# A change to a kernel

A Trainium2 kernel in Tile. Each change is traced through the code before it is run; then its result is given, and at the end why.

## The inputs

From the reference program:

~~~python
D_MODEL = 1024
BATCH = 1
SEQ = 256
DEPTH = 2
N_MIXERS = 2
N_POOL_LAYERS = (DEPTH + 1) // 2
N_ATTN_LAYERS = DEPTH // 2
ALPHA = (2.0 * DEPTH) ** 0.25
BETA = (8.0 * DEPTH) ** -0.25
LN_EPS = 1e-5
POOL_WINDOWS = (2, 4, 8, 16)
N_GROUPS = len(POOL_WINDOWS)
GROUP_W = D_MODEL // N_GROUPS
HEAD_DIM = 64
N_HEADS = D_MODEL // (2 * HEAD_DIM)
V_DIM = 2 * HEAD_DIM
D_ATTN = N_HEADS * V_DIM
Q_BLOCK = 128
NUM_BUCKETS = 32
MAX_EXACT = NUM_BUCKETS // 2
MAX_DISTANCE = 128
D_FF = ((int(math.ceil(8 * D_MODEL / 3)) + 255) // 256) * 256
DEPTH_2 = 1
N_HEADS_A = 8
N_HEADS_B = 8
D_A = N_HEADS_A * HEAD_DIM
D_B = N_HEADS_B * HEAD_DIM
N_IDX_HEADS = 8
IDX_DIM = 64
D_RNN = 512
N_RNN_BLOCKS = 8
RNN_BLOCK = D_RNN // N_RNN_BLOCKS
CONV_WIDTH = 4
LRU_C = 8.0
D_FF_2 = 4 * D_MODEL
MOBA_BLOCK = 256
MOBA_TOPK = 3
DSA_MAX_TOPK = 256
N_BUCKETS = 32
N_BRANCHES = 3
N_ATTN_HEADS = N_HEADS_A + N_HEADS_B
EPS = 1e-6
NEG = -1e30
D_IN = sum(IN_SPLITS)
_drawn_inputs = setup_inputs
def setup_inputs(seed=0):
    out = dict(first_inputs(seed))
    for name, value in second_inputs(seed + 1).items():
        if name != "x":
            out[name + "_2"] = value
    return out
def setup_inputs(seed=0):
    import zlib
    import numpy as np
    out = dict(_drawn_inputs(seed))
    spreads = {}
    factors = {'pool_scale': 4.373, 'subln_g': 5.042, 'b_r_2': 8.0, 'b_i_2': 6.576}
    for name, (base, spread) in spreads.items():
        noise = np.random.default_rng([zlib.crc32(name.encode()), seed]).standard_normal(out[name].shape)
        drawn = base * np.exp(spread * noise) if base else spread * noise
        out[name] = __import__('jax').numpy.asarray(drawn.astype(out[name].dtype))
    for name, factor in factors.items():
        out[name] = (out[name] * factor).astype(out[name].dtype)
    return out
~~~

## The kernel

This version passes the check below. Parts that the changes do not touch are left out, as marked.

~~~python
import math
from contextlib import ExitStack
import numpy as np
import concourse.bass as bass
import concourse.tile as tile
from concourse import mybir
from concourse.masks import make_identity
from concourse._compat import with_exitstack
F32 = mybir.dt.float32
F32R = mybir.dt.float32r
AF = mybir.ActivationFunctionType
ALU = mybir.AluOpType
PSUM = bass.MemoryType.PSUM
P = 128
D = 1024
T = 256
KT = D // P
D_FF = 2816
D_FF_2 = 4096
ALPHA = 4.0 ** 0.25
LN_EPS = 1e-5
EPS = 1e-6
LAMBDA_INIT = 0.8 - 0.6 * math.exp(-0.3)
NEG = -1e30
MARK = -3e38
IDX_SCALE = (8 ** -0.5) * (64 ** -0.5)
GELU_C = math.sqrt(2.0 / math.pi)
WINDOWS = (2, 4, 8, 16)
NREL = 383
W_BUFS = 4
RAW_BUFS = 5
QA, KA, VA, QB, KB, VB, QI, KI, XC, YC, GT = 0, 512, 1024, 1536, 2048, 2560, 3072, 3584, 3656, 4168, 4680
class Stream:
    def __init__(self, nc, pool, units):
        self.nc, self.pool, self.units = nc, pool, units
        self.raw, self.w, self.done = {}, {}, set()
        self.n_dma = self.n_split = self.n_used = 0
    def advance(self, n_dma=None, n_split=None):
        n_dma = 2 * len(self.units) if n_dma is None else n_dma
        n_split = len(self.units) if n_split is None else n_split
        while True:
            if self.n_dma < n_dma and self.n_dma < 2 * self.n_split + RAW_BUFS:
                i = self.n_dma
                src, (n, f) = self.units[i // 2]
                raw = self.pool.tile([P, n // 2, f], F32, tag="raw", name=f"raw{i}", bufs=RAW_BUFS)
# ... lines 46 to 50 left out
            if i < min(self.n_dma // 2, n_split) and (i < W_BUFS or self._free(i)):
                n, f = self.units[i][1]
                wh = self.pool.tile([P, n, f], F32R, tag="wh", name=f"wh{i}", bufs=W_BUFS)
                wl = self.pool.tile([P, n, f], F32R, tag="wl", name=f"wl{i}", bufs=W_BUFS)
                for h in range(2):
                    c = slice(h * (n // 2), (h + 1) * (n // 2))
                    raw = self.raw.pop(2 * i + h)
                    self.nc.scalar.copy(wh[:, c], raw)
                    self.nc.vector.tensor_sub(wl[:, c], raw, wh[:, c].bitcast(F32))
                self.w[i] = (wh, wl)
# ... lines 61 to 63 left out
    def _free(self, i):
        return len(self.done) > i - W_BUFS
    def take(self, n=1):
        out = []
        for _ in range(n):
            i = self.n_used
            assert i in self.w, f"unit {i} not loaded"
            out.append((i,) + self.w[i])
            self.n_used += 1
        return out
    def release(self, *us):
        for u in us:
            self.done.add(u[0])
        self.advance()
class Side:
    def __init__(self):
        self.active = []
    def add(self, gen, delay=0, after=(), first=False):
        self.active.insert(0 if first else len(self.active), [delay, gen, after])
        return gen
    def running(self, gens):
        return any(g in gens for _, g, _ in self.active)
    def tick(self):
        for e in list(self.active):
            if self.running(e[2]):
                continue
            if e[0]:
                e[0] -= 1
            elif next(e[1], self) is self:
                self.active.remove(e)
    def drain(self, *gens):
        while self.active if not gens else self.running(gens):
            self.tick()
@with_exitstack
def model_kernel(ctx: ExitStack, tc: tile.TileContext, a: dict, out: bass.AP, stop=None):
    nc = tc.nc
    sb = ctx.enter_context(tc.tile_pool(name="sb", bufs=1))
    ps = ctx.enter_context(tc.tile_pool(name="ps", bufs=1, space=PSUM))
    dr = ctx.enter_context(tc.tile_pool(name="dr", bufs=1, space=bass.MemoryType.DRAM))
    ctx.enter_context(tc.manual_schedule())
    uid = [0]
    BANKS = {"acc": 4, "mm": 2, "tr": 2}
    BUFS = {"rn": 6, "at": 8, "qk": 6, "gt": 4, "hh": 7, "hl": 7, "sm": 24, "bc": 4}
    def nm(s):
        uid[0] += 1
        return f"{s}_{uid[0]}"
    def bank(tag):
        return ps.tile([P, 512], F32, tag=tag, name=nm(tag), bufs=BANKS[tag])
    def gen(tag="rn", shape=(512,), dt=F32):
        return sb.tile([P] + list(shape), dt, tag=tag, name=nm(tag), bufs=BUFS[tag])
    def small(n):
        return gen("sm", (n,))
    def flat(t_):
        return t_.rearrange("p a b -> p (a b)")
    def pair(b):
        return b.rearrange("p (j c) -> p j c", j=2)
    side = Side()
    xs = [sb.tile([P, D], F32, name=f"x{t}") for t in range(2)]
    x2 = a["x"][0]
    band = [gen("qk", (4, P)) for _ in range(2)]
    tail = gen("qk", (4, 16))[0:16]
    x_tail = [gen("qk")[0:16] for _ in range(2)]
    load = nc.sync.dma_start
    load(xs[0][:, 0:512], x2[0:P, 0:512])
    load(band[0], a["c_band"][:, :, 0:P])
    load(xs[0][:, 512:D], x2[0:P, 512:D])
    def bcast(src, n=D):
        t_ = gen("bc", (n,))
        load(t_, bass.AP(src.tensor, src.offset, [[0, P], [1, n]]))
        return t_
    units = []
    def u_cols(w, c0, n=256):
        units.append((w.rearrange("(k p) f -> p k f", p=P)[:, :, c0:c0 + n], [w.shape[0] // P, n]))
    def u_rows(w, r0):
        units.append((w[r0:r0 + 256].rearrange("(k p) f -> p k f", p=P), [2, D]))
    def u_ffn(mats, down, n_a):
        nch = down.shape[0] // 256
        for c in range(nch):
            for m in mats:
                u_cols(m, c * 256)
            if c == n_a:
                for j in range(n_a):
                    u_rows(down, j * 256)
            elif c > n_a:
                u_rows(down, (c - 1) * 256)
        u_rows(down, (nch - 1) * 256)
# ... lines 150 to 154 left out
        u_cols(a["w_qkv"][0], 1024 + j * 256)
    u_cols(a["w_qkv"][0], 2048 + 768)
    for j in range(4):
        u_rows(a["w_o"][0], j * 256)
    u_ffn([a["w_gate"][1], a["w_up"][1]], a["w_down"][1], 2)
    w_in = a["w_in_2"][0]
    for c0 in (VA, VA + 256, VB, VB + 256):
        u_cols(w_in, c0)
    u_cols(w_in, KI, 72)
    for c0 in (QI, QI + 256, QA, KA, QA + 256, KA + 256, XC, YC, XC + 256, YC + 256, QB, KB, QB + 256, KB + 256):
        u_cols(w_in, c0)
    branches = (a["w_pa_2"][0], a["w_pb_2"][0], a["w_pc_2"][0])
    def u_gate(i, j):
        u_cols(w_in, GT + i * D + j * 256)
    def u_branch(i, j):
        u_cols(branches[i], j * 256)
    for i in (0, 2):
        for j in range(2):
            u_gate(i, j)
            u_branch(i, j)
    u_gate(1, 0)
    u_gate(1, 1)
    for j in range(4):
        if j > 1:
            for i in (0, 2):
                u_gate(i, j)
                u_branch(i, j)
            u_gate(1, j)
        u_branch(1, j)
        if j:
            u_rows(a["w_o_2"][0], (j - 1) * 256)
    u_rows(a["w_o_2"][0], 3 * 256)
    u_ffn([a["w_up_2"][0]], a["w_down_2"][0], 4)
    st = Stream(nc, sb, units)
    pw_raw = [sb.tile([P, 4, 256], F32, tag="raw", name=f"pw{h}", bufs=RAW_BUFS) for h in range(2)]
    pscale = bcast(a["pool_scale"][0])
# ... lines 191 to 194 left out
    load(tail, a["c_band"][112:P, :, P:144])
    for h in range(2):
        load(x_tail[h], x2[112:P, h * 512:(h + 1) * 512])
    ln_gb = bcast(a["ln_mix_g"][0]), bcast(a["ln_mix_b"][0])
    st.advance(3, 0)
    ident = sb.tile([P, P], F32, name="ident")
    make_identity(nc, ident)
    mhalf = sb.tile([P, 1], F32, name="mhalf")
    nc.gpsimd.memset(mhalf, -0.5)
    XTh = sb.tile([P, KT, T], F32R, name="XTh")
    XTl = sb.tile([P, KT, T], F32R, name="XTl")
    def split_from(src, h, l, scale=None):
        if scale is None:
            nc.scalar.copy(h, src)
            nc.vector.tensor_sub(l, src, h.bitcast(F32))
        else:
            nc.scalar.activation(h, src, AF.Copy if isinstance(scale, float) else AF.Identity, scale=scale)
            nc.vector.scalar_tensor_tensor(l, src, scale, h.bitcast(F32), op0=ALU.mult, op1=ALU.subtract)
    def mm3(o, lh, ll, rh, rl, first, last):
        nc.tensor.matmul(o, lhsT=lh, rhs=rh, start=first, stop=False)
        nc.tensor.matmul(o, lhsT=lh, rhs=rl, start=False, stop=False)
        nc.tensor.matmul(o, lhsT=ll, rhs=rh, start=False, stop=last)
    def proj_a(o, t, u):
        _, wh, wl = u
        s = slice(t * P, (t + 1) * P)
        for k in range(KT):
            mm3(o, XTh[:, k, s], XTl[:, k, s], wh[:, k], wl[:, k], k == 0, k == KT - 1)
    def proj_b(u, xT=None, n=256):
        _, wh, wl = u
        b = bank("mm")
        o = pair(b)
        nk = wh.shape[1]
        for j in range((n + P - 1) // P):
            m = min(P, n - j * P)
            c = slice(j * P, j * P + m)
            for k in range(nk):
                x_h, x_l = (XTh[:, k], XTl[:, k]) if xT is None else (xT[k // 2][0][:, k % 2], xT[k // 2][1][:, k % 2])
                mm3(o[:m, j], wh[:, k, c], wl[:, k, c], x_h, x_l, k == 0, k == nk - 1)
            if xT is None or j:
                side.tick()
        return b
    def down(acc, t, parts, first, last, halves=(0, 1)):
        s = slice(t * P, (t + 1) * P)
        for h in halves:
            c = slice(h * 512, (h + 1) * 512)
            for i, ((hh, hl), (_, wh, wl)) in enumerate(parts):
                for k in range(2):
                    mm3(acc[t][h], hh[:, k, s], hl[:, k, s], wh[:, k, c], wl[:, k, c],
                        first and i == 0 and k == 0, last and i == len(parts) - 1 and k == 1)
        if len(halves) == 2:
            side.tick()
    def accs():
        return [[bank("acc") for _ in range(2)] for _ in range(2)]
    def hidden():
        return gen("hh", (2, 256), F32R), gen("hl", (2, 256), F32R)
    def rsqrt(v, eps=None):
        n = v.shape[-1]
        if eps is not None:
            r = small(n)
            nc.vector.tensor_scalar_add(r, v, eps)
            v = r
        r2 = small(n)
        nc.gpsimd.tensor_tensor(r2, v, mhalf.to_broadcast([P, n]) if n > 1 else mhalf, ALU.pow)
        return r2
    HALF = (slice(0, 512), slice(512, 1024))
    def x_transposed(src, t, h):
        b = bank("tr")
        for k in range(4):
            nc.tensor.transpose(b[:, k * P:(k + 1) * P], src[:, k * P:(k + 1) * P], ident)
        s = slice(t * P, (t + 1) * P)
        split_from(b.rearrange("p (k c) -> p k c", k=4), XTh[:, 4 * h:4 * h + 4, s], XTl[:, 4 * h:4 * h + 4, s])
    def residual(t, acc, alpha, sums=None, squares=None):
        x = xs[t]
        for h, c in enumerate(HALF):
            if alpha is None:
                nc.vector.tensor_add(x[:, c], x[:, c], acc[h])
            else:
                nc.vector.scalar_tensor_tensor(x[:, c], x[:, c], alpha, acc[h], op0=ALU.mult, op1=ALU.add,
                                               accum_out=sums[:, h:h + 1])
            if squares is not None:
                square(x[:, c], squares[:, h:h + 1])
    def square(x, acc_col, bias=0.0):
        nc.scalar.activation(gen(), x, AF.Square, bias=bias, scale=1.0 / 32.0, accum_out=acc_col)
    def ln(t, acc, g, b):
# ... lines 279 to 293 left out
    def rms_apply(t, ss, g):
        v = small(1)
        nc.vector.tensor_scalar(v, ss[:, 0:1], ss[:, 1:2], EPS, op0=ALU.add, op1=ALU.add)
        rstd = rsqrt(v)
        y = [gen(), gen()]
        for h, c in enumerate(HALF):
            nc.vector.scalar_tensor_tensor(y[h], xs[t][:, c], rstd, g[:, c], op0=ALU.mult, op1=ALU.mult)
        return y
    def end_ln(t, acc, gb):
        ln(t, acc[t], *gb)
        yield
        for h, c in enumerate(HALF):
            x_transposed(xs[t][:, c], t, h)
    def end_ln_rms(t, acc, gb, g):
        ss = small(2)
        ln(t, acc[t], *gb)
        for h, c in enumerate(HALF):
            square(xs[t][:, c], ss[:, h:h + 1])
        y = rms_apply(t, ss, g)
        yield
        for h in range(2):
            x_transposed(y[h], t, h)
    def end_rms(t, acc, g):
        ss = small(2)
        residual(t, acc[t], None, squares=ss)
        y = rms_apply(t, ss, g)
        yield
        for h in range(2):
            x_transposed(y[h], t, h)
    def end_out(t, acc, g):
        ss = small(2)
        residual(t, acc[t], None, squares=ss)
        y = rms_apply(t, ss, g)
        for h, c in enumerate(HALF):
            nc.sync.dma_start(out[0][t * P:(t + 1) * P, c], y[h])
        yield
# ... lines 330 to 352 left out
        def transposed(mid, cs, t):
            tb = bank("tr")
            for i in range(2 * len(cs)):
                nc.tensor.transpose(tb[:, i * P:(i + 1) * P], mid[:, i * P:(i + 1) * P], ident)
            s = slice(t * P, (t + 1) * P)
            for i, c in enumerate(cs):
                split_from(tb[:, i * 256:(i + 1) * 256].rearrange("p (k c) -> p k c", k=2),
                           hT[c][0][:, :, s], hT[c][1][:, :, s])
# ... lines 361 to 403 left out
        def post_a(b):
            s, m = gen(shape=(256,)), gen(shape=(256,))
            nc.scalar.activation(s, b[:, 0:256], AF.Silu)
            nc.vector.tensor_mul(m, s, b[:, 256:512])
            return m
        def gate_b(b):
            s = gen()
            nc.scalar.activation(s, b, AF.Silu)
            return s
        def post_b(s, b):
            nc.vector.tensor_mul(s, s, b)
            return s
        return ffn(2, D_FF // 256, 2, post_a, gate_b, post_b, end, pending, aside=aside)
    R0 = dr.tile([24, NREL], F32, name="R0")
    Rd = dr.tile([24, P, NREL], F32, name="Rd")
    Rd_ap = Rd[:]
    nlam = sb.tile([P, 1], F32, name="nlam")
    sg = sb.tile([P, 1], F32, name="sg")
# ... lines 422 to 424 left out
    def load_small():
        load(tbl[0:32, 0:8], a["rel_table"])
        load(tbl[0:32, 8:24], a["rel_bias_2"])
        nc.gpsimd.memset(tbl[32:33, :], NEG)
        load(oh, a["c_onehot"])
        lp = a["lam_p"][0]
        load(lamb, bass.AP(lp.tensor, lp.offset, [[0, P], [1, 256]]))
        load(sg, a["subln_g"].rearrange("a v -> v a"))
    def position_bias():
        rb = bank("tr")
        nc.tensor.matmul(rb[:24, :NREL], lhsT=tbl, rhs=oh, start=True, stop=True)
        R = gen("gt", (NREL,))[:24]
# ... lines 437 to 447 left out
    def spread_bias(h0):
        load(Rd[h0:h0 + 4], R0[h0:h0 + 4][:, None, :].to_broadcast([4, P, NREL]))
    def load_bias(h0):
        bt = sb.tile([P, 4, T], F32, tag="bias", name=nm("bias"), bufs=2)
        load(bt, bass.AP(Rd_ap.tensor, Rd_ap.offset + h0 * P * NREL + 127, [[NREL - 1, P], [P * NREL, 4], [1, T]]))
        return bt
    pw = sb.tile([P, 8, 256], F32R, tag="wh", name="pw", bufs=W_BUFS).bitcast(F32)
# ... lines 455 to 478 left out
    def end_pool(t, pb):
        ln(t, pb, *ln_gb)
        yield
        for h, c in enumerate(HALF):
            x_transposed(xs[t][:, c], t, h)
# ... lines 484 to 492 left out
    def dump():
        next(pending, None)
        for t in range(2):
            nc.sync.dma_start(out[0][t * P:(t + 1) * P], xs[t])
# ... lines 497 to 499 left out
    def load_ln(g, b):
        gb1.append((bcast(g), bcast(b)))
    pending = swiglu(lambda t, acc: end_ln(t, acc, gb1[-1]), pending, {
        2: load_small, 3: lambda: load_ln(a["ln_ffn_g"][0], a["ln_ffn_b"][0]), 4: position_bias,
        5: lambda: spread_bias(0), 6: lambda: spread_bias(4)})
    if stop == "ffn0":
        return dump()
    def v_proj(v, n, pending):
        us = st.take(n)
        for t in range(2):
            if t:
                next(pending, None)
            for j0 in range(0, n, 2):
                b = bank("mm")
                js = range(j0, min(j0 + 2, n))
                for j in js:
                    proj_a(b[:, (j - j0) * 256:(j - j0 + 1) * 256], t, us[j])
                    if t:
                        st.release(us[j])
                nc.scalar.copy(v[t][:, j0 * 256:js[-1] * 256 + 256], b[:, 0:256 * len(js)])
    def v_last(v):
        u = st.take()[0]
        b = bank("mm")
        for t in range(2):
            proj_a(b[:, t * 256:(t + 1) * 256], t, u)
            if t:
                for i in range(2):
                    nc.scalar.copy(v[i][:, 768:1024], b[:, i * 256:(i + 1) * 256])
            side.tick()
        st.release(u)
    def proj_t():
        u = st.take()[0]
        b = proj_b(u)
        o = gen("qk", (2, 256))
        nc.scalar.copy(flat(o), b)
        st.release(u)
        return o
    SPAN = (slice(0, P), slice(P, 3 * P))
    def softmax_start(qT, kT, j, bias_of):
        bs = [bank("acc") for _ in range(2)]
        for t in range(2):
            for c in range(2):
                r = slice(c * 64, (c + 1) * 64)
                nc.tensor.matmul(bs[c][:, SPAN[t]], lhsT=qT[r, j, t * P:(t + 1) * P], rhs=kT[r, j, 0:P * (t + 1)],
                                 start=True, stop=True)
        nmx, sm = small(4), small(4)
        s = [gen("at", (384,)), gen("at", (384,))]
        for t in range(2):
            for c in range(2):
                i = 2 * t + c
                nc.vector.tensor_tensor_reduce(s[c][:, SPAN[t]], bs[c][:, SPAN[t]], bias_of(c, t), scale=-0.125,
                                               scalar=3e38, op0=ALU.add, op1=ALU.min, accum_out=nmx[:, i:i + 1])
            for c in range(2):
                i = 2 * t + c
                nc.scalar.activation(s[c][:, SPAN[t]], s[c][:, SPAN[t]], AF.Exp, bias=nmx[:, i:i + 1], scale=-1.0,
                                     accum_out=sm[:, i:i + 1])
        return s, sm
    def transpose3(src):
        tb = bank("tr")
        for k in range(3):
            nc.tensor.transpose(tb[:, k * P:(k + 1) * P], src[:, k * P:(k + 1) * P], ident)
        o = gen("at", (384,))
        nc.scalar.copy(o, tb[:, 0:384])
        return o
    def diff_head(qT, kT, j, head, hT, v, bias):
        (p0, p1), sm = softmax_start(qT, kT, j, lambda c, t: bias[head // 4][:, head % 4, P - t * P:T])
        yield
        rc, nr = small(4), small(2)
        nc.vector.reciprocal(rc, sm)
        nc.vector.tensor_scalar_mul(nr, rc.rearrange("p (t c) -> p c t", c=2)[:, 1], nlam)
        for t in range(2):
            nc.vector.tensor_scalar_mul(p0[:, SPAN[t]], p0[:, SPAN[t]], rc[:, 2 * t:2 * t + 1])
            nc.vector.scalar_tensor_tensor(p0[:, SPAN[t]], p1[:, SPAN[t]], nr[:, t:t + 1], p0[:, SPAN[t]],
                                           op0=ALU.mult, op1=ALU.add)
        yield
        aT = transpose3(p0)
        yield
        ob = bank("acc")
        vc = slice(head * P, (head + 1) * P)
        nc.tensor.matmul(ob[:, 0:P], lhsT=aT[:, 0:P], rhs=v[0][:, vc], start=True, stop=True)
        nc.tensor.matmul(ob[:, P:2 * P], lhsT=aT[:, P:2 * P], rhs=v[0][:, vc], start=True, stop=False)
        nc.tensor.matmul(ob[:, P:2 * P], lhsT=aT[:, 2 * P:3 * P], rhs=v[1][:, vc], start=False, stop=True)
        ss, ms = small(2), small(2)
        o = gen("at", (256,))
        for t in range(2):
            nc.scalar.activation(o[:, t * P:(t + 1) * P], ob[:, t * P:(t + 1) * P], AF.Square, accum_out=ss[:, t:t + 1])
        yield
        nc.vector.tensor_scalar(ms, ss, 1.0 / 128.0, LN_EPS, op0=ALU.mult, op1=ALU.add)
        rstd = rsqrt(ms)
        for t in range(2):
            c = slice(t * P, (t + 1) * P)
            nc.vector.tensor_scalar_mul(o[:, c], ob[:, c], rstd[:, t:t + 1])
        yield
        tb = bank("tr")
        for t in range(2):
            c = slice(t * P, (t + 1) * P)
            nc.tensor.transpose(tb[:, c], o[:, c], ident)
        split_from(tb[:, 0:256], hT[0][:, j], hT[1][:, j], sg)
    bias = [load_bias(0), load_bias(4)]
    v = [gen("bc", (D,)) for _ in range(2)]
    v_proj(v, 3, pending)
    hts = []
    heads = []
    for j in range(4):
        qT, kT = proj_t(), proj_t()
        hts.append(hidden())
        for i in range(2):
            heads.append(side.add(diff_head(qT, kT, i, 2 * j + i, hts[j], v, bias), 2 * i if j < 3 else i))
    v_last(v)
    gb = bcast(a["ln_mix_g"][1]), bcast(a["ln_mix_b"][1])
    parts = list(zip(hts, st.take(4)))
    acc = [[bank("mm"), bank("mm")], None]
    for j in range(2):
        down(acc, 0, parts[j:j + 1], j == 0, False)
    side.drain(*heads[:6])
    down(acc, 0, parts[2:3], False, False)
    side.drain()
    acc[1] = [bank("acc"), bank("acc")]
    down(acc, 1, parts[:1], True, False)
    st.release(parts[0][1])
    pending = finish_layer(acc, lambda t, acc: end_ln(t, acc, gb), parts[3:], parts[1:])
    if stop == "attn":
        return dump()
    cw = sb.tile([P, 4, 4], F32, name="cw")
    par = sb.tile([P, 4, 4], F32, name="par")
    nbri = sb.tile([P, 2, 4], F32, name="nbri")
    sp8 = sb.tile([P, 3, 4], F32, name="sp8")
    def load_rnn():
        def vec4(w):
            return w.rearrange("(c p) -> p c", p=P)
        for i in range(4):
            load(cw[:, i], vec4(a["conv_w_2"][0, i]))
        for i, n_ in enumerate(("conv_b_2", "b_r_2", "b_i_2", "lru_lambda_2")):
            load(par[:, i], vec4(a[n_][0]))
    def rnn_params():
        nc.vector.tensor_scalar_mul(nbri, par[:, 1:3], -1.0)
        lam = par[:, 3]
        nl, ab, e, z, z2, ser = (small(4) for _ in range(6))
        nc.vector.tensor_scalar_mul(nl, lam, -1.0)
        nc.vector.tensor_tensor(ab, lam, nl, ALU.min)
        nc.scalar.activation(e, ab, AF.Exp)
        nc.vector.tensor_scalar_add(z, e, 2.0)
        nc.vector.reciprocal(z, z)
        nc.vector.tensor_mul(z, z, e)
        nc.vector.tensor_mul(z2, z, z)
        nc.vector.tensor_scalar(ser, z2, 1.0 / 17.0, 1.0 / 15.0, op0=ALU.mult, op1=ALU.add)
        for d in (13, 11, 9, 7, 5, 3, 1):
            nc.vector.tensor_mul(ser, ser, z2)
            nc.vector.tensor_scalar_add(ser, ser, 1.0 / d)
        nc.vector.tensor_mul(ser, ser, z)
        nc.vector.tensor_scalar(nl, nl, 0.0, None, op0=ALU.max)
        nc.vector.scalar_tensor_tensor(sp8[:, 0], ser, 2.0, nl, op0=ALU.mult, op1=ALU.add)
        nc.vector.tensor_scalar_mul(sp8[:, 1], sp8[:, 0], -8.0)
        nc.vector.tensor_scalar_mul(sp8[:, 2], sp8[:, 0], -16.0)
        nc.vector.tensor_scalar_mul(sp8[:, 0], sp8[:, 0], 8.0)
    rg = []
    pending = swiglu(lambda t, acc: end_ln_rms(t, acc, gb1[-1], rg[0]), pending, {
        2: load_rnn, 3: lambda: load_ln(a["ln_ffn_g"][1], a["ln_ffn_b"][1]),
        4: lambda: rg.append(bcast(a["norm_mix_g_2"][0])), 5: lambda: spread_bias(8), 6: lambda: spread_bias(12),
        7: lambda: spread_bias(16), 8: lambda: spread_bias(20), 9: rnn_params})
    if stop == "ffn1":
        return dump()
    bias_a = [load_bias(8), load_bias(12)]
    v = [gen("bc", (D,)) for _ in range(2)]
    v_proj(v, 4, pending)
    wri = gen("bc", (2, 4, P))
    nc.gpsimd.memset(wri, 0.0)
    for i, n_ in enumerate(("w_r_2", "w_i_2")):
        w = a[n_][0].rearrange("(c two) p d -> two p c d", two=2)
        for q in range(2):
            load(wri[q * 64:(q + 1) * 64, i, :, q * 64:(q + 1) * 64], w[q])
    u = st.take()[0]
    kb_ = proj_b(u, n=72)
    kwT = gen("at", (T,))
    kiT = gen("at", (T,))
    nc.scalar.copy(kwT[:72], kb_[:72, 0:T])
    nc.scalar.copy(kiT[0:64], kb_[:64, 0:T])
    load(kiT[64:128], kwT[0:64])
    st.release(u)
    qiT = [proj_t(), proj_t()]
    wi = sb.tile([P, 2, 8], F32, name="wi")
    wks = [sb.tile([P, P * (t + 1)], F32, name=f"wk{t}") for t in range(2)]
    def indexer():
        tb = bank("tr")
        for t in range(2):
            nc.tensor.transpose(tb[:, t * P:t * P + 72], kwT[:72, t * P:(t + 1) * P], ident[:72, :72])
        for t in range(2):
            nc.vector.tensor_copy(wi[:, t], tb[:, t * P + 64:t * P + 72])
        yield
        for t in range(2):
            nk = P * (t + 1)
            sc = gen("at", (T,))[:, 0:nk]
            for hp in range(4):
                sv = [bank("acc")[:, 0:nk] for _ in range(2)]
                rl = [gen("at", (T,))[:, 0:nk] for _ in range(2)]
                qv = qiT[hp // 2]
                for c in range(2):
                    r = slice(c * 64, (c + 1) * 64)
                    nc.tensor.matmul(sv[c], lhsT=qv[r, hp % 2, t * P:(t + 1) * P], rhs=kiT[r, 0:nk],
                                     start=True, stop=True)
                for c in range(2):
                    nc.scalar.activation(rl[c], sv[c], AF.Relu)
                    w = wi[:, t, 2 * hp + c:2 * hp + c + 1]
                    if hp == 0 and c == 0:
                        nc.vector.tensor_scalar_mul(sc, rl[c], w)
                    else:
                        nc.vector.scalar_tensor_tensor(sc, rl[c], w, sc, op0=ALU.mult, op1=ALU.add)
                if hp % 2:
                    yield
            nc.vector.tensor_scalar_mul(sc, sc, IDX_SCALE)
            nc.gpsimd.affine_select(wks[t], sc, pattern=[[-1, nk]], compare_op=ALU.is_ge, fill=NEG, base=t * P,
                                    channel_multiplier=1)
    bias0 = []
    bias_b = {}
    def select_keys():
        for t in range(2):
            wk = wks[t]
            for r in range(8):
                m8 = small(8)
                nc.vector.max(m8, wk)
                nc.vector.match_replace(wk, m8, wk, MARK)
                if r % 4 == 3 or (t and r % 2):
                    yield
            nc.vector.tensor_scalar(wk, wk, MARK, 8.0 * NEG, op0=ALU.not_equal, op1=ALU.mult)
    def mask_bias(j):
        bias_b[j] = load_bias(16 + 4 * j)
        if not j:
            bias0.append(gen("bc", (8, P)))
        yield
        yield
        nc.vector.tensor_tensor(bias0[0][:, 4 * j:4 * j + 4], bias_b[j][:, :, P:T],
                                wks[0][:, None, :].to_broadcast([P, 4, P]), ALU.add)
        yield
        nc.vector.tensor_tensor(bias_b[j], bias_b[j], wks[1][:, None, :].to_broadcast([P, 4, T]), ALU.add)
    ycT = [hidden(), hidden()]
    def recurrent(j, xr, y):
        xc, rg_, ig, tt, av = (gen(shape=(2, T)) for _ in range(5))
        for i in range(2):
            c = 2 * j + i
            xp = xr[:, i]
            nc.vector.tensor_scalar(xc[:, i], xp, cw[:, 3, c:c + 1], par[:, 0, c:c + 1], op0=ALU.mult, op1=ALU.add)
            for w in range(1, 4):
                nc.vector.scalar_tensor_tensor(xc[:, i, w:], xp[:, :T - w], cw[:, 3 - w, c:c + 1], xc[:, i, w:],
                                               op0=ALU.mult, op1=ALU.add)
            yield
        gbk = [bank("tr"), bank("tr")]
        for gi, dst in enumerate((rg_, ig)):
            for i in range(2):
                c = 2 * j + i
                nc.tensor.matmul(gbk[gi][:, i * T:(i + 1) * T], lhsT=wri[:, gi, c], rhs=xc[:, i], start=True, stop=True)
                nc.scalar.activation(dst[:, i], gbk[gi][:, i * T:(i + 1) * T], AF.Exp, bias=nbri[:, gi, c:c + 1],
                                     scale=-1.0)
        yield
        for dst in (rg_, ig):
            nc.vector.tensor_scalar(dst, dst, 1.0, 1e18, op0=ALU.add, op1=ALU.min)
        nc.vector.tensor_mul(tt, rg_, ig)
        nc.vector.reciprocal(tt[:, 0], tt[:, 0])
        yield
        nc.vector.reciprocal(tt[:, 1], tt[:, 1])
        nc.vector.tensor_mul(av, tt, rg_)
        yield
        nc.vector.tensor_mul(rg_, tt, ig)
        nc.vector.tensor_mul(ig, av, xc)
        for i in range(2):
            c = 2 * j + i
            nc.scalar.activation(tt[:, i], rg_[:, i], AF.Tanh, scale=sp8[:, 0, c:c + 1])
            nc.scalar.activation(av[:, i], rg_[:, i], AF.Exp, scale=sp8[:, 1, c:c + 1])
            nc.scalar.activation(xc[:, i], rg_[:, i], AF.Exp, scale=sp8[:, 2, c:c + 1])
        yield
        nc.vector.scalar_tensor_tensor(tt, xc, 1.0, tt, op0=ALU.add, op1=ALU.mult)
        nc.vector.tensor_scalar_max(tt, tt, 1e-30)
        nc.scalar.activation(tt, tt, AF.Sqrt)
        y2 = xc
        nc.vector.tensor_mul(y2, y, y)
        yield
        nc.vector.tensor_mul(ig, ig, tt)
        hs = rg_
        for i in range(2):
            nc.vector.tensor_tensor_scan(hs[:, i], av[:, i], ig[:, i], 0.0, ALU.mult, ALU.add)
        yield
        nc.vector.tensor_scalar(y2, y2, 0.044715, 1.0, op0=ALU.mult, op1=ALU.add)
        nc.vector.tensor_mul(y2, y2, y)
        nc.scalar.activation(y2, y2, AF.Tanh, scale=GELU_C)
        yield
        nc.vector.scalar_tensor_tensor(y, y2, 1.0, y, op0=ALU.add, op1=ALU.mult)
        nc.vector.tensor_mul(y, y, hs)
        split_from(y, *ycT[j], 0.5)
    def head_pair(qT, kT, j, pr, b0, b1, v0, yT):
        p, sm = softmax_start(qT, kT, j, lambda c, t: (b0, b1)[t](2 * pr + c))
        yield
        rc = small(4)
        nc.vector.reciprocal(rc, sm)
        for t in range(2):
            for c in range(2):
                nc.vector.tensor_scalar_mul(p[c][:, SPAN[t]], p[c][:, SPAN[t]], rc[:, 2 * t + c:2 * t + c + 1])
        yield
        yield
        pT = [transpose3(p[c]) for c in range(2)]
        yield
        yield
        ob = bank("acc")
        for k in range(2):
            for c in range(2):
                r = slice(c * 64, (c + 1) * 64)
                vc = slice(v0 + (2 * pr + c) * 64, v0 + (2 * pr + c + 1) * 64)
                q = slice(k * P, T)
                nc.tensor.matmul(ob[r, q], lhsT=v[k][:, vc], rhs=pT[c][:, (0, T)[k]:(T, 384)[k]],
                                 start=k == 0, stop=k == 1, skip_group_check=True)
        split_from(ob[:, 0:T], yT[0][:, pr % 2], yT[1][:, pr % 2])
    yaT = [hidden(), hidden()]
    ybT = []
    ind = side.add(indexer())
    ma, d = [], []
    def heads_of(pairs, j, qT, kT, b0, b1, v0, yT, after=()):
        for i in range(2):
            g = head_pair(qT, kT, i, 2 * j + i, b0, b1, v0, yT)
            pairs.append(side.add(g, 0 if j else 3 * i, pairs[i:i + 1] if j else after, True))
    def moba(j):
        heads_of(ma, j, proj_t(), proj_t(), lambda h: bias_a[j][:, h % 4, P:T], lambda h: bias_a[j][:, h % 4], 0, yaT[j])
    def dsa(j, after):
        heads_of(d, j, proj_t(), proj_t(), lambda h: bias0[0][:, h], lambda h: bias_b[j][:, h % 4], 512, ybT[j], after)
    moba(0)
    sel = side.add(select_keys(), after=[ind])
    moba(1)
    xr, y = proj_t(), proj_t()
    rec = side.add(recurrent(0, xr, y), after=[sel])
    xr, y = proj_t(), proj_t()
    side.add(recurrent(1, xr, y), after=[rec])
    masks = [side.add(mask_bias(j), after=[sel] + ma[2 * j:2 * j + 2], first=True) for j in range(2)]
    ybT.extend((hidden(), hidden()))
    dsa(0, masks[:1])
    dsa(1, ())
    def gate():
        u = st.take()[0]
        b = proj_b(u)
        g = gen("gt")
        nc.scalar.activation(g, b, AF.Tanh, scale=0.5)
        st.release(u)
        return g
    def branch(g, yT):
        u = st.take()[0]
        b = proj_b(u, yT)
        nc.vector.scalar_tensor_tensor(g, g, 1.0, b, op0=ALU.add, op1=ALU.mult)
        st.release(u)
    m = []
    for j in range(2):
        g = gate()
        branch(g, yaT)
        m.append(g)
    for j in range(2):
        g = gate()
        branch(g, ycT)
        nc.vector.tensor_add(m[j], m[j], g)
    gbs = [gate(), gate()]
    side.drain()
    rg2 = bcast(a["norm_mlp_g_2"][0])
    acc = None
    prev = None
    late = []
    for j in range(4):
        if j < 2:
            mj, g = m[j], gbs[j]
        else:
            mj = gate()
            branch(mj, yaT)
            g = gate()
            branch(g, ycT)
            nc.vector.tensor_add(mj, mj, g)
            g = gate()
        branch(g, ybT)
        nc.vector.tensor_add(mj, mj, g)
        if acc is None:
            acc = accs()
        if j:
            u = st.take()[0]
            down(acc, 0, [(prev, u)], j == 1, False)
            if j == 3:
                late.append((prev, u))
            else:
                down(acc, 1, [(prev, u)], j == 1, False)
                st.release(u)
        prev = hidden()
        split_from(mj, flat(prev[0]), flat(prev[1]), 0.5)
    late.append((prev, st.take()[0]))
    pending = finish_layer(acc, lambda t, acc: end_rms(t, acc, rg2), late[-1:], late)
    if stop == "mix":
        return dump()
    rg3 = []
    def post(b):
        s = gen()
        nc.scalar.activation(s, b, AF.Relu)
        nc.vector.tensor_mul(s, s, b)
        return s
    ffn(1, D_FF_2 // 256, 4, post, post, None, lambda t, acc: end_out(t, acc, rg3[0]), pending,
        aside={5: lambda: rg3.append(bcast(a["final_norm_g_2"]))})
_INS = ['x', 'pool_w', 'pool_scale', 'w_qkv', 'w_o', 'lam_p', 'subln_g', 'rel_table', 'w_gate', 'w_up', 'w_down',
        'ln_mix_g', 'ln_mix_b', 'ln_ffn_g', 'ln_ffn_b', 'rel_bias_2', 'norm_mix_g_2', 'w_in_2', 'conv_w_2',
# ... lines 897 to 900 left out
    tt = np.arange(T)
    for g, win in enumerate(WINDOWS):
        cnt = np.minimum(tt + 1, win)
        src, dst = tt[:, None], tt[None, :]
# ... lines 905 to 918 left out
def build(inputs, stop=None):
    import concourse.bacc as _bacc
    nc = _bacc.Bacc("TRN2", target_bir_lowering=False, num_devices=1)
    arrays, args = {}, {}
    for name, v in [(n, inputs[n]) for n in _INS] + list(_constants().items()):
        v = np.ascontiguousarray(v)
        arrays[f"in_{name}_dram"] = v
        args[name] = nc.dram_tensor(f"in_{name}_dram", v.shape, mybir.dt.from_np(v.dtype), kind="ExternalInput").ap()
    out = nc.dram_tensor("out_0_dram", (1, T, D), F32, kind="ExternalOutput").ap()
    with tile.TileContext(nc) as tc:
        model_kernel(tc, args, out, stop)
    return nc, arrays
def kernel(**inputs):
    from concourse.bass_utils import run_bass_kernel_spmd as _run
    nc, arrays = build(inputs)
    r = _run(nc, [arrays], core_ids=[0])
    return r.results[0]["out_0_dram"]
~~~

## The check

Each version is built for the chip and then run in the instruction-level simulator with its race detector on. The run must end, and the outputs must be finite and agree with the reference within bounds. A version can fail by a data race, a semaphore race, a deadlock, NaN or inf, wrong values, a read of memory that it has not written, or a refusal by the build. The simulator fills memory that was never written with NaN and refuses most reads of bytes that still belong to an earlier tile. Tile gives a tile its slot at its first write; tiles of one tag take their slots in the order in which the code first writes them, while other ready work may be reordered; a deadlock over slots is found when the kernel is built.

## Change 1, to the kernel above

~~~diff
--- before.py
+++ after.py
@@ -29,6 +29,7 @@
 NREL = 383
 W_BUFS = 4
 RAW_BUFS = 5
+DEBUG = 1
 QA, KA, VA, QB, KB, VB, QI, KI, XC, YC, GT = 0, 512, 1024, 1536, 2048, 2560, 3072, 3584, 3656, 4168, 4680
 class Stream:
     def __init__(self, nc, pool, units):
@@ -93,6 +94,7 @@
                 self.active.remove(e)
     def drain(self, *gens):
         while self.active if not gens else self.running(gens):
+            if DEBUG: print("drain", [(g.__name__, e, g.gi_frame.f_lineno, len(a)) for e, g, a in self.active])
             self.tick()
 @with_exitstack
 def model_kernel(ctx: ExitStack, tc: tile.TileContext, a: dict, out: bass.AP, stop=None):
@@ -103,7 +105,7 @@
     ctx.enter_context(tc.manual_schedule())
     uid = [0]
     BANKS = {"acc": 4, "mm": 2, "tr": 2}
-    BUFS = {"rn": 6, "at": 8, "qk": 6, "gt": 4, "hh": 7, "hl": 7, "sm": 24, "bc": 4}
+    BUFS = {"rn": 8, "at": 6, "qk": 6, "gt": 4, "hh": 7, "hl": 7, "sm": 14, "bc": 4}
     def nm(s):
         uid[0] += 1
         return f"{s}_{uid[0]}"
@@ -161,7 +163,7 @@
     for c0 in (VA, VA + 256, VB, VB + 256):
         u_cols(w_in, c0)
     u_cols(w_in, KI, 72)
-    for c0 in (QI, QI + 256, QA, KA, QA + 256, KA + 256, XC, YC, XC + 256, YC + 256, QB, KB, QB + 256, KB + 256):
+    for c0 in (QI, QI + 256, QA, KA, QA + 256, KA + 256, XC, XC + 256, YC, YC + 256, QB, KB, QB + 256, KB + 256):
         u_cols(w_in, c0)
     branches = (a["w_pa_2"][0], a["w_pb_2"][0], a["w_pc_2"][0])
     def u_gate(i, j):
@@ -171,9 +173,10 @@
     for i in (0, 2):
         for j in range(2):
             u_gate(i, j)
+        for j in range(2):
             u_branch(i, j)
-    u_gate(1, 0)
-    u_gate(1, 1)
+    for j in range(2):
+        u_gate(1, j)
     for j in range(4):
         if j > 1:
             for i in (0, 2):
@@ -201,6 +204,10 @@
     make_identity(nc, ident)
     mhalf = sb.tile([P, 1], F32, name="mhalf")
     nc.gpsimd.memset(mhalf, -0.5)
+    one = sb.tile([P, 1], F32, name="one")
+    nc.gpsimd.memset(one, 1.0)
+    tiny = sb.tile([P, 1], F32, name="tiny")
+    nc.gpsimd.memset(tiny, 1e-30)
     XTh = sb.tile([P, KT, T], F32R, name="XTh")
     XTl = sb.tile([P, KT, T], F32R, name="XTl")
     def split_from(src, h, l, scale=None):
@@ -535,7 +542,7 @@
         st.release(u)
         return o
     SPAN = (slice(0, P), slice(P, 3 * P))
-    def softmax_start(qT, kT, j, bias_of):
+    def softmax(qT, kT, j, bias_of, out):
         bs = [bank("acc") for _ in range(2)]
         for t in range(2):
             for c in range(2):
@@ -549,11 +556,14 @@
                 i = 2 * t + c
                 nc.vector.tensor_tensor_reduce(s[c][:, SPAN[t]], bs[c][:, SPAN[t]], bias_of(c, t), scale=-0.125,
                                                scalar=3e38, op0=ALU.add, op1=ALU.min, accum_out=nmx[:, i:i + 1])
+        yield
+        for t in range(2):
             for c in range(2):
                 i = 2 * t + c
                 nc.scalar.activation(s[c][:, SPAN[t]], s[c][:, SPAN[t]], AF.Exp, bias=nmx[:, i:i + 1], scale=-1.0,
                                      accum_out=sm[:, i:i + 1])
-        return s, sm
+        out.extend((s, sm))
+        yield
     def transpose3(src):
         tb = bank("tr")
         for k in range(3):
@@ -562,8 +572,9 @@
         nc.scalar.copy(o, tb[:, 0:384])
         return o
     def diff_head(qT, kT, j, head, hT, v, bias):
-        (p0, p1), sm = softmax_start(qT, kT, j, lambda c, t: bias[head // 4][:, head % 4, P - t * P:T])
-        yield
+        sx = []
+        yield from softmax(qT, kT, j, lambda c, t: bias[head // 4][:, head % 4, P - t * P:T], sx)
+        (p0, p1), sm = sx
         rc, nr = small(4), small(2)
         nc.vector.reciprocal(rc, sm)
         nc.vector.tensor_scalar_mul(nr, rc.rearrange("p (t c) -> p c t", c=2)[:, 1], nlam)
@@ -622,7 +633,6 @@
         return dump()
     cw = sb.tile([P, 4, 4], F32, name="cw")
     par = sb.tile([P, 4, 4], F32, name="par")
-    nbri = sb.tile([P, 2, 4], F32, name="nbri")
     sp8 = sb.tile([P, 3, 4], F32, name="sp8")
     def load_rnn():
         def vec4(w):
@@ -632,7 +642,6 @@
         for i, n_ in enumerate(("conv_b_2", "b_r_2", "b_i_2", "lru_lambda_2")):
             load(par[:, i], vec4(a[n_][0]))
     def rnn_params():
-        nc.vector.tensor_scalar_mul(nbri, par[:, 1:3], -1.0)
         lam = par[:, 3]
         nl, ab, e, z, z2, ser = (small(4) for _ in range(6))
         nc.vector.tensor_scalar_mul(nl, lam, -1.0)
@@ -718,7 +727,7 @@
                 m8 = small(8)
                 nc.vector.max(m8, wk)
                 nc.vector.match_replace(wk, m8, wk, MARK)
-                if r % 4 == 3 or (t and r % 2):
+                if t or r % 2:
                     yield
             nc.vector.tensor_scalar(wk, wk, MARK, 8.0 * NEG, op0=ALU.not_equal, op1=ALU.mult)
     def mask_bias(j):
@@ -732,70 +741,81 @@
         yield
         nc.vector.tensor_tensor(bias_b[j], bias_b[j], wks[1][:, None, :].to_broadcast([P, 4, T]), ALU.add)
     ycT = [hidden(), hidden()]
-    def recurrent(j, xr, y):
-        xc, rg_, ig, tt, av = (gen(shape=(2, T)) for _ in range(5))
-        for i in range(2):
-            c = 2 * j + i
-            xp = xr[:, i]
-            nc.vector.tensor_scalar(xc[:, i], xp, cw[:, 3, c:c + 1], par[:, 0, c:c + 1], op0=ALU.mult, op1=ALU.add)
-            for w in range(1, 4):
-                nc.vector.scalar_tensor_tensor(xc[:, i, w:], xp[:, :T - w], cw[:, 3 - w, c:c + 1], xc[:, i, w:],
-                                               op0=ALU.mult, op1=ALU.add)
-            yield
-        gbk = [bank("tr"), bank("tr")]
-        for gi, dst in enumerate((rg_, ig)):
+    def recurrent(xr, y):
+        xc, r, u, (tt0, a0) = ([gen(shape=(2, T)) for _ in range(2)] for _ in range(4))
+        for j in range(2):
             for i in range(2):
                 c = 2 * j + i
-                nc.tensor.matmul(gbk[gi][:, i * T:(i + 1) * T], lhsT=wri[:, gi, c], rhs=xc[:, i], start=True, stop=True)
-                nc.scalar.activation(dst[:, i], gbk[gi][:, i * T:(i + 1) * T], AF.Exp, bias=nbri[:, gi, c:c + 1],
-                                     scale=-1.0)
-        yield
-        for dst in (rg_, ig):
-            nc.vector.tensor_scalar(dst, dst, 1.0, 1e18, op0=ALU.add, op1=ALU.min)
-        nc.vector.tensor_mul(tt, rg_, ig)
-        nc.vector.reciprocal(tt[:, 0], tt[:, 0])
-        yield
-        nc.vector.reciprocal(tt[:, 1], tt[:, 1])
-        nc.vector.tensor_mul(av, tt, rg_)
-        yield
-        nc.vector.tensor_mul(rg_, tt, ig)
-        nc.vector.tensor_mul(ig, av, xc)
-        for i in range(2):
-            c = 2 * j + i
-            nc.scalar.activation(tt[:, i], rg_[:, i], AF.Tanh, scale=sp8[:, 0, c:c + 1])
-            nc.scalar.activation(av[:, i], rg_[:, i], AF.Exp, scale=sp8[:, 1, c:c + 1])
-            nc.scalar.activation(xc[:, i], rg_[:, i], AF.Exp, scale=sp8[:, 2, c:c + 1])
-        yield
-        nc.vector.scalar_tensor_tensor(tt, xc, 1.0, tt, op0=ALU.add, op1=ALU.mult)
-        nc.vector.tensor_scalar_max(tt, tt, 1e-30)
-        nc.scalar.activation(tt, tt, AF.Sqrt)
-        y2 = xc
-        nc.vector.tensor_mul(y2, y, y)
-        yield
-        nc.vector.tensor_mul(ig, ig, tt)
-        hs = rg_
-        for i in range(2):
-            nc.vector.tensor_tensor_scan(hs[:, i], av[:, i], ig[:, i], 0.0, ALU.mult, ALU.add)
-        yield
-        nc.vector.tensor_scalar(y2, y2, 0.044715, 1.0, op0=ALU.mult, op1=ALU.add)
-        nc.vector.tensor_mul(y2, y2, y)
-        nc.scalar.activation(y2, y2, AF.Tanh, scale=GELU_C)
-        yield
-        nc.vector.scalar_tensor_tensor(y, y2, 1.0, y, op0=ALU.add, op1=ALU.mult)
-        nc.vector.tensor_mul(y, y, hs)
-        split_from(y, *ycT[j], 0.5)
+                nc.scalar.activation(xc[j][:, i], xr[j][:, i], AF.Identity, bias=par[:, 0, c:c + 1],
+                                     scale=cw[:, 3, c:c + 1])
+        yield
+        for j in range(2):
+            for i in range(2):
+                c = 2 * j + i
+                for w in range(1, 4):
+                    nc.vector.scalar_tensor_tensor(xc[j][:, i, w:], xr[j][:, i, :T - w], cw[:, 3 - w, c:c + 1],
+                                                   xc[j][:, i, w:], op0=ALU.mult, op1=ALU.add)
+                yield
+        yield
+        for j in range(2):
+            for gi, dst in enumerate((r[j], u[j])):
+                b = bank("tr")
+                for i in range(2):
+                    c = 2 * j + i
+                    nc.tensor.matmul(b[:, i * T:(i + 1) * T], lhsT=wri[:, gi, c], rhs=xc[j][:, i], start=True,
+                                     stop=True)
+                    nc.scalar.activation(dst[:, i], b[:, i * T:(i + 1) * T], AF.Sigmoid, bias=par[:, 1 + gi, c:c + 1])
+                yield
+        for j in range(2):
+            nc.vector.tensor_mul(u[j], u[j], xc[j])
+        av = [a0, r[0]]
+        th, e2 = [tt0, xc[0]], xc
+        for j in range(2):
+            for i in range(2):
+                c = 2 * j + i
+                z = r[j][:, i]
+                nc.scalar.activation(e2[j][:, i], z, AF.Exp, scale=sp8[:, 2, c:c + 1])
+                nc.scalar.activation(th[j][:, i], z, AF.Tanh, scale=sp8[:, 0, c:c + 1])
+                nc.scalar.activation(av[j][:, i], z, AF.Exp, scale=sp8[:, 1, c:c + 1])
+                yield
+            nc.vector.scalar_tensor_tensor(th[j], e2[j], 1.0, th[j], op0=ALU.add, op1=ALU.mult)
+        y2 = [xc[1], r[1]]
+        for j in range(2):
+            nc.scalar.activation(y2[j], y[j], AF.Square)
+            nc.scalar.activation(y2[j], y2[j], AF.Identity, scale=0.044715, bias=one)
+        yield
+        for j in range(2):
+            nc.vector.tensor_mul(y2[j], y2[j], y[j])
+        for j in range(2):
+            nc.scalar.activation(th[j], th[j], AF.Sqrt, bias=tiny)
+        yield
+        for j in range(2):
+            nc.vector.tensor_mul(u[j], u[j], th[j])
+            nc.scalar.activation(y2[j], y2[j], AF.Tanh, scale=GELU_C)
+        for j in range(2):
+            for i in range(2):
+                nc.vector.tensor_tensor_scan(th[j][:, i], av[j][:, i], u[j][:, i], 0.0, ALU.mult, ALU.add)
+        yield
+        for j in range(2):
+            nc.vector.scalar_tensor_tensor(y[j], y2[j], 1.0, y[j], op0=ALU.add, op1=ALU.mult)
+            nc.vector.tensor_mul(y[j], y[j], th[j])
+        yield
+        for j in range(2):
+            nc.scalar.activation(ycT[j][0], y[j], AF.Copy, scale=0.5)
+        yield
+        for j in range(2):
+            nc.vector.scalar_tensor_tensor(ycT[j][1], y[j], 0.5, ycT[j][0].bitcast(F32), op0=ALU.mult, op1=ALU.subtract)
     def head_pair(qT, kT, j, pr, b0, b1, v0, yT):
-        p, sm = softmax_start(qT, kT, j, lambda c, t: (b0, b1)[t](2 * pr + c))
-        yield
+        sx = []
+        yield from softmax(qT, kT, j, lambda c, t: (b0, b1)[t](2 * pr + c), sx)
+        p, sm = sx
         rc = small(4)
         nc.vector.reciprocal(rc, sm)
         for t in range(2):
             for c in range(2):
                 nc.vector.tensor_scalar_mul(p[c][:, SPAN[t]], p[c][:, SPAN[t]], rc[:, 2 * t + c:2 * t + c + 1])
         yield
-        yield
         pT = [transpose3(p[c]) for c in range(2)]
-        yield
         yield
         ob = bank("acc")
         for k in range(2):
@@ -805,7 +825,10 @@
                 q = slice(k * P, T)
                 nc.tensor.matmul(ob[r, q], lhsT=v[k][:, vc], rhs=pT[c][:, (0, T)[k]:(T, 384)[k]],
                                  start=k == 0, stop=k == 1, skip_group_check=True)
-        split_from(ob[:, 0:T], yT[0][:, pr % 2], yT[1][:, pr % 2])
+        h, l = yT[0][:, pr % 2], yT[1][:, pr % 2]
+        nc.scalar.copy(h, ob[:, 0:T])
+        yield
+        nc.vector.tensor_sub(l, ob[:, 0:T], h.bitcast(F32))
     yaT = [hidden(), hidden()]
     ybT = []
     ind = side.add(indexer())
@@ -813,7 +836,7 @@
     def heads_of(pairs, j, qT, kT, b0, b1, v0, yT, after=()):
         for i in range(2):
             g = head_pair(qT, kT, i, 2 * j + i, b0, b1, v0, yT)
-            pairs.append(side.add(g, 0 if j else 3 * i, pairs[i:i + 1] if j else after, True))
+            pairs.append(side.add(g, 2 if j else 4 * i, pairs[i:i + 1] if j else after, True))
     def moba(j):
         heads_of(ma, j, proj_t(), proj_t(), lambda h: bias_a[j][:, h % 4, P:T], lambda h: bias_a[j][:, h % 4], 0, yaT[j])
     def dsa(j, after):
@@ -821,10 +844,9 @@
     moba(0)
     sel = side.add(select_keys(), after=[ind])
     moba(1)
-    xr, y = proj_t(), proj_t()
-    rec = side.add(recurrent(0, xr, y), after=[sel])
-    xr, y = proj_t(), proj_t()
-    side.add(recurrent(1, xr, y), after=[rec])
+    xr = proj_t(), proj_t()
+    y = proj_t(), proj_t()
+    rec = side.add(recurrent(xr, y))
     masks = [side.add(mask_bias(j), after=[sel] + ma[2 * j:2 * j + 2], first=True) for j in range(2)]
     ybT.extend((hidden(), hidden()))
     dsa(0, masks[:1])
@@ -841,15 +863,15 @@
         b = proj_b(u, yT)
         nc.vector.scalar_tensor_tensor(g, g, 1.0, b, op0=ALU.add, op1=ALU.mult)
         st.release(u)
-    m = []
+    m = [gate(), gate()]
+    side.drain(*ma)
     for j in range(2):
-        g = gate()
-        branch(g, yaT)
-        m.append(g)
+        branch(m[j], yaT)
+    gcs = [gate(), gate()]
+    side.drain(rec)
     for j in range(2):
-        g = gate()
-        branch(g, ycT)
-        nc.vector.tensor_add(m[j], m[j], g)
+        branch(gcs[j], ycT)
+        nc.vector.tensor_add(m[j], m[j], gcs[j])
     gbs = [gate(), gate()]
     side.drain()
     rg2 = bcast(a["norm_mlp_g_2"][0])
~~~

### Trace

1. The hunks, in order.
- `DEBUG = 1` and a `print` in `Side.drain`: Python only.
- `BUFS`: "rn" 6→8, "at" 8→6, "sm" 24→14.
- Unit order: `XC, XC + 256, YC, YC + 256`; two gates before two branches.
- New SBUF constants `one`, `tiny`, memset on GpSimd.
- `softmax_start` becomes the generator `softmax`, with a yield between reduce and Exp; `diff_head` and `head_pair` use `yield from`.
- `nbri` removed; `select_keys` yields more often.
- `recurrent` rewritten for both halves: eight "rn" tiles, four "tr" banks, aliases `av`, `th`, `e2`, `y2`.
- `head_pair`: two yields dropped, final split in two steps; delays in `heads_of` changed.
- One `recurrent` call without `after`; `side.drain(*ma)` and `side.drain(rec)` added; "gt" tiles `m`, `gcs`.

2. Unit order against `take`. Consumption is `m` gates (0,0),(0,1), branches (0,0),(0,1), `gcs` gates (2,0),(2,1), branches (2,0),(2,1), then `gbs`. The list is built in that order. `xr` takes XC, XC+256 and `y` takes YC, YC+256, so `xr[j][:, i]` is channel block `c = 2 * j + i`. The indices agree.

3. Tag "at" at 6 in the first attention block. A head writes `s0, s1` on its step 1, `aT` on step 5, `o` on step 6. Each `proj_t` ticks twice, so a j-trip is four ticks. Heads h0, h1 start on ticks 1, 3; h2, h3 on 5, 7; h4, h5 on 9, 11.
- Tick 3: h0 and h1 hold 4 tiles; h0's `p1` is last read here, leaving 3.
- Tick 5: h0 takes `aT` (4), its `p0` ends; h1's `p1` ends; h2 takes 2 (4).
- Tick 6: h0 takes `o` (5), `aT` ends (4).
- Tick 7: h1 takes `aT` (5) and drops `p0`; h2 drops `p1`; h3 takes 2 (5).
- Tick 8: h0's `o` ends; h1 swaps `aT` for `o`. Ticks 9 to 12 repeat this with a peak of 5.
- Tick 13: h4 swaps `p0` for `aT`, h5 drops `p1`; h3's `o` ended on tick 12; h6 takes 2: live are h4 `aT`, h5 `p0`, two of h6, so 4.
- Tick 14: h4 swaps to `o`; h7 (delay 1) takes 2: 6.
- Tick 15: h5 comes first in the list and needs `aT` as a seventh tile. Live: h4 `o`, h5 `p0`, h6's two, h7's two.

4. Does tick 15 deadlock? h5's `aT` is first written by `nc.scalar.copy(o, tb[:, 0:384])`, and its `p0` is last read by the three transposes issued just before. That slot is released before the copy needs one, so the count at the write is 6. The same correction lowers the `aT` counts of step 3 by one. Later on tick 15 h6 drops `p1`; tick 16 has h5's `o` at a count of at most 6. Tick numbers 13 onward rest on `v_last` and `down`, both printed. The count fits with no slot to spare.

5. Tag "at" in the second block. `kwT`, `kiT` are live; the indexer adds `sc` and `rl`. Ticks: t1, t2 come from `moba(0)`'s first `proj_t`, and so on. The indexer runs t1 (`kwT` ends), t2 to t5, and finishes on t6. Pair ma0 starts on t5 with 2 tiles, beside `kiT` and `sc`; `rl[0]`, `rl[1]` make 6. On t6 the indexer ends. ma0 takes `pT` on t8, each `pT[c]` after `p[c]` is read. ma1 starts on t9, before or after ma0's `ob` matmuls: 4 tiles. ma2 waits for ma0 and two more ticks; at most two pairs overlap, 4 tiles. Six slots hold this.

6. Banks "acc" (4). On t5 ma0's two `bs` are read by the reduces in the same step, then the indexer takes 2. `ob` is now held across one yield: one pair's `ob` plus another's two `bs` is 3. In `diff_head`, `ob` lives two steps as before. "tr" banks in `recurrent` are written and read inside one step. "sm" at 14: each head holds `nmx, sm, rc, nr`, then `ss, ms, r2`; four heads in different phases stay near 10, and `rnn_params` takes 6 beside the norm scalars. Space: "rn" grows 2×2048 bytes, "at" shrinks 2×1536; the growth is about 1 KiB and the total cannot be formed from the printed lines.

7. The aliases in `recurrent`. `av = [a0, r[0]]`, `th, e2 = [tt0, xc[0]], xc`, `y2 = [xc[1], r[1]]`.
- j=0: `e2[0]` = `xc[0]`, `th[0]` = `tt0`, `av[0]` = `a0`. `xc[0]` was last read by `tensor_mul(u[j], u[j], xc[j])`, issued earlier. The combine writes `tt0` from `xc[0]`.
- j=1, i=0: `e2[1]` = `xc[1]`; Tanh writes `th[1][:, 0]` = `xc[0][:, 0]`, after the j=0 combine; Exp writes `r[0][:, 0]`, whose last read as `z` was in j=0. `z` is `r[1]`, untouched. The combine for j=1 reads `xc[1]` and writes `xc[0]`.
- `y2[0]` = `xc[1]` is written after that combine; `y2[1]` = `r[1]` after its last use as `z`.
- The scan writes `th[j]` after `tensor_mul(u[j], u[j], th[j])`, and reads `av[j]`, `u[j]`, which are other tiles.
Each overwrite follows the last read in code order, on tracked tiles. Eight tiles fill eight "rn" slots; `swiglu`'s last `y` tiles were consumed in `v_proj`, and the next `gen()` follows `side.drain()`.

8. Values. Is Sigmoid with `bias=par[:, 1 + gi, c:c + 1]` the old gate? The old code formed 1/(1+exp(-x-b)); `gi`=0 gives r with `b_r_2`, `gi`=1 the input gate with `b_i_2`. Both match. The clamp `tensor_scalar_max(tt, tt, 1e-30)` became `bias=tiny`. Can Sqrt see a negative? r ≥ 0 and `sp8[:, 0]` = 8·softplus ≥ 0, so tanh ≥ 0 and (e2+1) > 0. If r reached 0, the argument would be 1e-30, a normal fp32 value; the root is finite. `Identity(0.044715·y² + 1)` equals the old expression. `one` and `tiny` are memset at the start. `mhalf`, `one`, `tiny` share no partitions across cores in these memsets.

9. Issue order of readers. `branch(m[j], yaT)` follows `side.drain(*ma)`, `branch(gcs[j], ycT)` follows `side.drain(rec)`, so `yaT`, `ycT` are written first. dsa(1)'s pairs wait on d0, d1 only; do they read `bias_b[1]` before `mask_bias(1)` has added? mask1 starts after `sel`, ma2, ma3. `sel` has 12 yields from about t7 and ends near t19; ma3 ends near t24, so mask1 ends near t28. ma2 ends near t20, mask0 waits only ma0, ma1 and ends near t23. d0 is added after t20, starts near t24, takes seven ticks to be removed, and d2 waits two more: near t33. That is after t28.

10. Tag "qk" (6). `xr`, `y` are four tiles. `moba(1)`'s qT, kT live until ma3's softmax. ma1 runs t9 to t14 or t15, so ma3 starts near t17. Written by t16: qT, kT, `xr[0]`, `xr[1]` (t10, t12), `y[0]`, `y[1]` (t14, t16): 6. dsa(0)'s first `proj_t` ticks t17, t18 before its copy. ma1 is added after t4 with delay 4: steps on t9 to t13 yield five times (reduce, Exp, scale, transpose, copy), t14 removes it. ma3 sits in front of ma1 in the list, so it counts down on t15, t16 and runs on t17, releasing qT, kT. dsa(0) takes both slots (t18, t20): 6 again.

11. dsa(1) needs a seventh "qk" tile after t22. `recurrent` starts on t17: step 1 the Identity, steps 2 to 5 (t18 to t21) the convolutions, so `xr[0]` ends on t19 and `xr[1]` on t21. Both slots are free before the copies after t22 and t24. "hh" (7): `ycT` 2, `yaT` 2, `ybT` 2, one `prev`. "gt" (4): `m` 2, `gcs` 2; `gbs` follow the adds that end `gcs`. "bc" (4): `v` 2, `wri`, `bias0`.

12. Weighing. No fault is certain. The slot counts of "at", "qk" and "rn" reach their limits exactly, so a deadlock at build is the main risk, then SBUF space. The riskiest new access is the seventh "qk" write in `dsa(1, ())`, closed by the convolution loop ending on t21. The forecast is a pass.

Verdict before the run: it passes the check (chance of passing: 62 in 100).

### Result

The version passed the check.

## Why change 1 passed

A near version deadlocked:

~~~text
DeadlockException: Deadlock detected!
Tile raw227_7563 (needed by I-7564, InstDMACopy from kernel.py::46) is waiting for a slot of tag 'raw' of pool 'sb' (bufs=5); all of that tag's slots are held by raw222_7339, raw223_7421, raw224_7423, raw225_7473, raw226_7475.
Tile gt_675_7555 (needed by I-7556, InstActivation from kernel.py::855) is waiting for a slot of tag 'gt' of pool 'sb' (bufs=4); all of that tag's slots are held by gt_634_7088, gt_643_7182, gt_650_7268, gt_661_7413.
Tile mm_678_7610 (needed by I-7611, InstMatmult from kernel.py::218) is waiting for a slot of tag 'mm' of pool 'ps' (bufs=2); all of that tag's slots are held by mm_667_7477, mm_676_7567.
[cut]
~~~

From that version to this one:

~~~diff
--- before.py
+++ after.py
@@ -30,4 +30,5 @@
 W_BUFS = 4
 RAW_BUFS = 5
+DEBUG = 1
 QA, KA, VA, QB, KB, VB, QI, KI, XC, YC, GT = 0, 512, 1024, 1536, 2048, 2560, 3072, 3584, 3656, 4168, 4680
 class Stream:
@@ -94,4 +95,5 @@
     def drain(self, *gens):
         while self.active if not gens else self.running(gens):
+            if DEBUG: print("drain", [(g.__name__, e, g.gi_frame.f_lineno, len(a)) for e, g, a in self.active])
             self.tick()
 @with_exitstack
@@ -169,10 +171,11 @@
     def u_branch(i, j):
         u_cols(branches[i], j * 256)
-    u_gate(1, 0)
-    u_gate(1, 1)
     for i in (0, 2):
         for j in range(2):
             u_gate(i, j)
+        for j in range(2):
             u_branch(i, j)
+    for j in range(2):
+        u_gate(1, j)
     for j in range(4):
         if j > 1:
@@ -844,5 +847,5 @@
     xr = proj_t(), proj_t()
     y = proj_t(), proj_t()
-    side.add(recurrent(xr, y))
+    rec = side.add(recurrent(xr, y))
     masks = [side.add(mask_bias(j), after=[sel] + ma[2 * j:2 * j + 2], first=True) for j in range(2)]
     ybT.extend((hidden(), hidden()))
@@ -861,14 +864,14 @@
         nc.vector.scalar_tensor_tensor(g, g, 1.0, b, op0=ALU.add, op1=ALU.mult)
         st.release(u)
-    m = []
+    m = [gate(), gate()]
+    side.drain(*ma)
+    for j in range(2):
+        branch(m[j], yaT)
+    gcs = [gate(), gate()]
+    side.drain(rec)
+    for j in range(2):
+        branch(gcs[j], ycT)
+        nc.vector.tensor_add(m[j], m[j], gcs[j])
     gbs = [gate(), gate()]
-    for j in range(2):
-        g = gate()
-        branch(g, yaT)
-        m.append(g)
-    for j in range(2):
-        g = gate()
-        branch(g, ycT)
-        nc.vector.tensor_add(m[j], m[j], g)
     side.drain()
     rg2 = bcast(a["norm_mlp_g_2"][0])
~~~

The rule, from the code and the message: tag "gt" has 4 slots, and a tile waits at its first write until a holder's last reader is done.

Here the peak is 4: `m = [gate(), gate()]` and `gcs = [gate(), gate()]`. `gbs = [gate(), gate()]` stands after `nc.vector.tensor_add(m[j], m[j], gcs[j])`, which ends both `gcs` tiles and depends on no later gate. The kernel before the change was protected in the same way, with `gbs` last.

The near version took `gbs` first, its units moved ahead to match, then `m[0]` and `m[1]`: four tiles. The gate for `ycT` is a fifth. The message shows gt_675_7555, needed by the activation I-7556, waiting on gt_634_7088, gt_643_7182, gt_650_7268 and gt_661_7413, likely `gbs[0]`, `gbs[1]`, `m[0]`, `m[1]`.

None can end first. `m[0]` needs the add of the fifth tile, `m[1]` the add of a sixth, and each `gbs[j]` is last read by `tensor_add(mj, mj, g)`, which follows that add on `m[j]`. The cycle holds on every schedule. The "mm" and "raw" waits likely follow: the stalled Tanh keeps its bank, and under `tc.manual_schedule()` the `nc.scalar.copy(wh[:, c], raw)` calls traced after it stand behind it, so their raw tiles stay held.

That deadlock is found at build, so no program reaches a chip. This version passed in the simulator; on the chip it is not run.

The trace in hindsight. The forecast was right. Step 11's "gt" count decided it, though step 12 ranked "qk" riskier.

Step 3: "`aT` on step 5, `o` on step 6" is false; they come on steps 4 and 5. The ledger from tick 5 on is off with it: h0's `o` ends on tick 7, not 8, h3's on tick 13, not 12, the count stays at 4 or below through tick 13, and h5's `o` is written on tick 15, not on tick 16 as step 4 has it. The peak of 6 falls on tick 14; on tick 15 h4's `o` ends first, so the "seventh tile" of steps 3 and 4 never arises.

Step 9: "seven ticks to be removed" is six; "mask0 waits only ma0, ma1" omits `sel`. Recounted: `sel` runs t6 to t18, mask0 ends t22, d0 starts t23, ma2 ends t18, ma3 t22, mask1 t26, d2 starts t31; the order holds.

Step 6's "near 10" was a guess; steps 6 and 7 rested on left-out `ffn` and `ln` lines. The pass settles the slot and space doubts.

To carry over. When a change moves a tile's first write earlier among tiles of one tag, count the live tiles at each later first write against `bufs`, and check that some holder's last read or write neither depends on the waiting tile nor, under `tc.manual_schedule()`, stands or waits behind that tile's first write in an engine's order.
